# A change to a kernel

A Trainium2 kernel in Tile. Each change is traced through the code before it is run; then its result is given, and at the end why.

## The inputs

From the reference program:

~~~python
D_MODEL = 1024
BATCH = 1
SEQ = 512
DEPTH = 2
HEAD_DIM = 64
GRID_W = 64
BLOCK = 128
NA_HEADS = 8
NA_ROW_K = 8
NA_COL_K = 16
SW_Q_HEADS = 8
SW_KV_HEADS = 2
SW_WINDOW = 128
DIFF_HEADS = 4
N_BRANCH = 3
BRANCH_W = 512
D_FF = 2816
ROPE_THETA = 10000.0
EPS = 1e-6
NEG = -1e30
A_W = NA_HEADS * HEAD_DIM
B_QW = SW_Q_HEADS * HEAD_DIM
B_KVW = SW_KV_HEADS * HEAD_DIM
C_QKW = 2 * DIFF_HEADS * HEAD_DIM
C_VW = DIFF_HEADS * 2 * HEAD_DIM
SPLIT_SIZES = (A_W, A_W, A_W, B_QW, B_KVW, B_KVW, C_QKW, C_QKW, C_VW, N_BRANCH * D_MODEL)
IN_COLS = sum(SPLIT_SIZES)
kernel_name = "hybrid_natten_swa_diffattn_macaron_encoder"
_drawn_inputs = setup_inputs
def setup_inputs(seed: int = 0) -> dict:
    key = jax.random.key(seed)
    ks = jax.random.split(key, 24)
    L, D, F = DEPTH, D_MODEL, D_FF
    def nrm(k, shape, scale):
        return jax.random.normal(k, shape, jnp.float32) * scale
    def gain(k, n):
        return 1.0 + nrm(k, (L, n), 0.05)
    return {
        "x": nrm(ks[0], (BATCH, SEQ, D), 1.0),
        "ffn1_pre_g": gain(ks[1], D),
        "ffn1_w_gu": nrm(ks[2], (L, D, 2 * F), D ** -0.5),
        "ffn1_w_down": nrm(ks[3], (L, F, D), F ** -0.5),
        "ffn1_post_g": gain(ks[4], D),
        "mix_pre_g": gain(ks[5], D),
        "w_in": nrm(ks[6], (L, D, IN_COLS), D ** -0.5),
        "na_rpb": nrm(ks[7], (L, NA_HEADS, 2 * NA_ROW_K - 1, 2 * NA_COL_K - 1), 0.5),
        "sw_sink": nrm(ks[8], (L, SW_Q_HEADS), 1.0),
        "diff_lambda_q1": nrm(ks[9], (L, HEAD_DIM), 0.1),
        "diff_lambda_k1": nrm(ks[10], (L, HEAD_DIM), 0.1),
        "diff_lambda_q2": nrm(ks[11], (L, HEAD_DIM), 0.1),
        "diff_lambda_k2": nrm(ks[12], (L, HEAD_DIM), 0.1),
        "diff_subln_g": gain(ks[13], 2 * HEAD_DIM),
        "w_branch": nrm(ks[14], (L, N_BRANCH, BRANCH_W, D), BRANCH_W ** -0.5),
        "b_gate": nrm(ks[15], (L, N_BRANCH, D), 0.1),
        "w_out": nrm(ks[16], (L, D, D), D ** -0.5),
        "mix_post_g": gain(ks[17], D),
        "ffn2_pre_g": gain(ks[18], D),
        "ffn2_w_gu": nrm(ks[19], (L, D, 2 * F), D ** -0.5),
        "ffn2_w_down": nrm(ks[20], (L, F, D), F ** -0.5),
        "ffn2_post_g": gain(ks[21], D),
    }
def setup_inputs(seed=0):
    import zlib
    import numpy as np
    out = dict(_drawn_inputs(seed))
    spreads = {}
    factors = {'sw_sink': 8.0, 'diff_lambda_q1': 2.938, 'ffn2_post_g': 2.669}
    for name, (base, spread) in spreads.items():
        noise = np.random.default_rng([zlib.crc32(name.encode()), seed]).standard_normal(out[name].shape)
        drawn = base * np.exp(spread * noise) if base else spread * noise
        out[name] = __import__('jax').numpy.asarray(drawn.astype(out[name].dtype))
    for name, factor in factors.items():
        out[name] = (out[name] * factor).astype(out[name].dtype)
    return out
~~~

## The kernel

This version passes the check below. Parts that the changes do not touch are left out, as marked.

~~~python
import math
from contextlib import ExitStack
import numpy as np
import concourse.bass as bass
import concourse.tile as tile
from concourse import mybir
from concourse._compat import with_exitstack
F32 = mybir.dt.float32
F32R = mybir.dt.float32r
AF = mybir.ActivationFunctionType
ALU = mybir.AluOpType
AX = mybir.AxisListType
P = 128
L = 2
D = 1024
KD = D // P
T = 512
NT = T // P
FF = 2816
KF = FF // P
HALVES = (slice(0, T // 2), slice(T // 2, T))
WHOLE = slice(0, T)
EPS = 1e-6
NEG = -1e30
WB = 8
AHEAD = 2
# ... lines 27 to 29 left out
KS = 8
KP = KF - 2 * KS
# ... lines 32 to 35 left out
QA, KA, VA, QB, KB, VB, QC, KC, VC, GL = 0, 4, 8, 12, 16, 17, 18, 22, 26, 30
# ... lines 37 to 58 left out
ORDER = """
# ... lines 60 to 74 left out
    at = 1024
# ... lines 76 to 85 left out
    at = 0
# ... lines 87 to 94 left out
def encoder_kernel(ctx: ExitStack, tc: tile.TileContext, order, xT, wts, cols, rows, rpb, consts, tables, out):
    nc = tc.nc
    PSUM = bass.MemoryType.PSUM
    cp = ctx.enter_context(tc.tile_pool(name="cp", bufs=1))
    sb = ctx.enter_context(tc.tile_pool(name="sb", bufs=1))
    ps = ctx.enter_context(tc.tile_pool(name="ps", bufs=1, space=PSUM))
    dr = ctx.enter_context(tc.tile_pool(name="dr", bufs=1, space=bass.MemoryType.DRAM))
    phase = [None]
    BUFS = {"X": 6, "n": 2, "wr": 3, "wp": 4}
    ABUFS = {"f": {"t": 4, "x": 10}, "m": {"t": 5, "h": 4, "rr": 2, "tx": 5, "st": 16, "g": 10, "s": 2, "pt": 4}}
    PBUFS = {"mm": 4, "at": 3, "o": 1}
    def open_phase(kind):
        pool = ExitStack()
        phase[0] = (kind, pool.enter_context(tc.tile_pool(name=nm("ph"), bufs=1, reuse_waits="tile")))
# ... lines 109 to 111 left out
    def nm(s):
        serial[0] += 1
        return f"{s}{serial[0]}"
    def big(tag, dt=F32, shape=(P, T), name="v"):
        if tag in BUFS:
            return sb.tile(list(shape), dt, tag=tag, name=nm(name), bufs=BUFS[tag])
        kind, pool = phase[0]
        return pool.tile(list(shape), dt, tag=tag, name=nm(name), bufs=ABUFS[kind][tag])
    def small(tag, w=4, bufs=4):
        return sb.tile([P, w], F32, tag=tag, name=nm(tag), bufs=bufs)
    def bank(tag):
        return ps.tile([P, T], F32, tag=tag, name=nm(tag), bufs=PBUFS[tag])
    V, A, G, PE = nc.vector, nc.scalar, nc.gpsimd, nc.tensor
    def f(t):
        return t.bitcast(F32)
# ... lines 127 to 130 left out
    epst = cp.tile([P, 1], F32, tag="eps", name="eps")
# ... lines 132 to 136 left out
    ident = cons[:, 384:512]
# ... lines 138 to 140 left out
    HB = WB // 2
    stream = {"raw": [], "ready": [], "made": 0, "held": {}, "limit": 0, "stop": NTILES * 2, "later": [], "pace": 1, "eng": nc.scalar, "beside": []}
# ... lines 143 to 145 left out
    def holder(tag):
        return lambda: [big(tag, F32R, (P, HB, P), name="w") for _ in range(2)]
    def fetch(parts, eng=None):
        raw = sb.tile([P, WB, P], F32, tag="wr", name=nm("wr"), bufs=BUFS["wr"])
        src = wts[len(stream["raw"])].rearrange("p (a b) -> p a b", b=P)
        for c in range(0, WB, WB // parts):
            cs = slice(c, c + WB // parts)
            (eng or stream["eng"]).dma_start(raw[:, cs, :], src[:, cs, :])
        stream["raw"].append(raw)
    def ensure(n):
        while stream["made"] < min(n, stream["stop"]):
# ... lines 157 to 159 left out
            raw = stream["raw"][i // 2][:, i % 2 * HB : i % 2 * HB + HB, :]
# ... lines 161 to 168 left out
    def step():
        n = len(order)
        if n % HB == 0:
            upto = n // HB + 1 + AHEAD
            if n // HB < stream["limit"]:
                upto = min(upto, stream["limit"])
# ... lines 175 to 189 left out
    extra, down, sums = [], {}, {}
    def quarter(k, u):
        return KP + KS * (int(k[1]) - 1) + 2 * u, HB * (int(k[0]) - 1)
    for l in range(L):
        for which in (1, 2):
            name = f"ffn{which}_w_down"
            places = {(k, u): quarter(k, u) for k in ("11", "12", "21", "22") for u in range(KS // 2)}
            places.update({(f"n{n + 1}", u): (2 * u, HB * n) for n in range(2) for u in range(KP // 2)})
            for key, (r, c) in places.items():
                src = wts[(NSTREAM + len(extra)) // WB].rearrange("p (a b) -> p a b", a=2)
                extra.extend((name, l, r + i, c + n) for i in range(2) for n in range(HB))
# ... lines 201 to 214 stand in the diff
        mark = G.tensor_copy(small("mark", 1, 2), src)
        with tc.issue_after(mark.ins):
            for call in calls:
                call()
    G.memset(ones, 1.0)
    G.memset(epst, EPS)
    nc.scalar.dma_start(colt, cols)
    A.activation(dummy, ones[:, 0:1], AF.Copy)
    kept = []
    def first_loads(hT):
        def load(hs, *bs):
            for b in bs:
                nc.sync.dma_start(hT[:, b, hs], xT[b * P : (b + 1) * P, hs])
# ... lines 228 to 237 left out
        for _ in range(WARM):
            PE.matmul(warm[:, :P], ones, ones, start=True, stop=True)
        V.tensor_scalar(out=half, in0=colt, scalar1=0.5, scalar2=None, op0=ALU.mult)
    def mm3(acc, w, x, start, stop):
        if len(x[0].shape) == 3:
            acc = acc.rearrange("p (a b) -> p a b", a=2)
        PE.matmul(acc, w[0], x[0], start=start, stop=False)
        PE.matmul(acc, w[0], x[1], start=False, stop=False)
        PE.matmul(acc, w[1], x[0], start=False, stop=stop)
    def dense(blocks, X, tags=("mm",), i=None, accs=None, ws=None, midway=None, hooks={}):
        accs = accs or [bank(tags[n % len(tags)]) for n in range(len(blocks))]
        kept = []
# ... lines 250 to 260 left out
    def dense1(name, l, c, X, r0=0, tag="mm", midway=None):
        return dense([(name, l, r0, c)], X, (tag,), midway=midway)[0]
    def split(src, tag="a", scale=None, shape=(P, T)):
        hi = big(tag, F32R, shape, name="hi")
        lo = big(tag, F32R, shape, name="lo")
        if scale is None:
            A.activation(hi, src, AF.Copy)
            V.tensor_tensor(out=lo, in0=src, in1=f(hi), op=ALU.subtract)
        else:
            A.activation(hi, src, AF.Copy, scale=scale)
            V.scalar_tensor_tensor(out=lo, in0=src, scalar=scale, in1=f(hi), op0=ALU.mult, op1=ALU.subtract)
        return hi, lo
# ... lines 273 to 284 left out
        V.tensor_scalar(out=ms[:, :nt], in0=tot[:, :nt], scalar1=1.0 / n, scalar2=EPS, op0=ALU.mult, op1=ALU.add)
        A.activation(r[:, :nt], ms[:, :nt], AF.Sqrt)
        V.reciprocal(out=r[:, :nt], in_=r[:, :nt])
        return spread(r, nt)
    class Squares:
        def __init__(self):
            self.acc, self.seen = None, []
        def add(self, eng, src, cs):
            if cs not in self.seen and WHOLE not in self.seen:
                if self.acc is None:
                    self.acc = big("t", name="ss")
                self.seen.append(cs)
                A.activation(self.acc[:, cs], src, AF.Square)
                return
            sq = big("t", name="sq")
            A.activation(sq[:, cs], src, AF.Square)
# ... lines 301 to 313 stand in the diff
        dense(first, X, (), 1, accs, ws)
        return accs
    def firsts_of(l, phase):
        if phase == 1:
            return [("w_in", l, 0, c) for c in (QA, KA, VA)]
        gu = f"ffn{1 if phase == 0 else 2}_w_gu"
        return [(gu, l, 0, 0), (gu, l, 0, KF), (gu, l, 0, 1)]
    def ordered():
        return tc.manual_schedule(engines={PE.engine, A.engine, V.engine})
    class Operand:
        def __init__(self, raw):
            form = (P, 2, KD // 2, T // 2)
            def tiles(tag, dt, name):
                return [sb.tile(list(form), dt, tag=tag, name=nm(name), bufs=BUFS[tag]) for _ in range(2)]
            self.hi, self.lo = [], []
            for _ in range(2):
                for part in (self.hi, self.lo):
                    part.append(sb.tile(list(form), F32R, tag="X", name=nm("X"), bufs=BUFS["X"]))
            self.raw = tiles("n", F32, "n") if raw else None
# ... lines 333 to 340 stand in the diff
            for n, x in enumerate(factors):
                if x != 1.0:
# ... lines 343 to 349 stand in the diff
        def gain(self, halves, name, l):
            at = l * ROWW + ROWS + GAINS.index(name) * D
# ... lines 352 to 414 stand in the diff
        for l in range(L):
            lam_init = 0.8 - 0.6 * math.exp(-0.3 * l)
            e = small("lam", 2, 2)
            for i in range(2):
                pr = small("lampr", 64, 1)
                V.tensor_tensor(out=pr, in0=rowt[:, l, 128 * i : 128 * i + 64], in1=rowt[:, l, 128 * i + 64 : 128 * i + 128], op=ALU.mult)
                V.tensor_reduce(out=e[:, i : i + 1], in_=pr, axis=AX.X, op=ALU.add)
# ... lines 422 to 429 left out
    def ffn(l, which, X, accs):
        gu, dn = f"ffn{which}_w_gu", f"ffn{which}_w_down"
        HK, HT = KD // 2, T // 2
        pool = phase[0][1]
        first = X is None
        plain = 6 if first else 4
        def z(tag, dt=F32R, shape=(P, 2, T)):
            return pool.tile(list(shape), dt, tag=tag, name=nm(tag), bufs=1)
        def spare(tag):
            def take():
                t = z(tag, shape=(P, 2, HB, P))
                return t[:, 0], t[:, 1]
            return take
# ... lines 443 to 445 left out
        between = None
        if first:
            hT = z("a1", F32, (P, KD, T))
            first_loads(hT)
            X = Operand(False)
            def operand(i):
                for b in range(KD):
                    src = hT[:, b, HALVES[i]]
                    p, q = (t[:, i, :] for t in X.blocks[b])
                    A.activation(p, src, AF.Copy, scale=gcol(b))
                    V.scalar_tensor_tensor(out=q, in0=src, scalar=gcol(b), in1=f(p), op0=ALU.mult, op1=ALU.subtract)
            operand(0)
            rowt = z("lt4", F32).rearrange("p a b -> p (a b)")[:, : L * ROWS].rearrange("p (a b) -> p a b", a=L)
            nc.sync.dma_start(rowt, rows.rearrange("(a b) -> a b", a=L)[:, :ROWS].partition_broadcast(P))
# ... lines 460 to 467 stand in the diff
        def place(m):
            if m < KP:
                if m == 0:
                    few.append(z("ap", F32, (P, KP, T)))
                acts[m] = few[0][:, m, :]
            elif m < KP + KS:
                if m == KP:
                    low2[0] = z("a1", F32, (P, 2, KS, HT))
                    low2[1] = []
                acts[m] = low2[0][:, :, m - KP, :]
            else:
                k = m - KP - KS
                if k % HK == 0:
                    low2[1].append(sb.tile([P, 2, HK, HT], F32, tag="n", name=nm("a2"), bufs=BUFS["n"]))
                acts[m] = low2[1][k // HK][:, :, k % HK, :]
# ... lines 483 to 490 stand in the diff
                    t = sb.tile([P, 2, T], F32R, tag="wp", name=nm("part"), bufs=BUFS["wp"])
                    parts.append([t[:, 0, :], t[:, 1, :]])
                else:
                    parts.append([big("t", F32R, name="part") for _ in range(2)])
            for k in range(2):
                p, q, a = PH[u][k], PL[u][k], few[0][:, 2 * u + k, :]
                A.activation(p, a, AF.Copy)
                V.tensor_tensor(out=q, in0=a, in1=f(p), op=ALU.subtract)
# ... lines 499 to 511 left out
        hi, lo, raw = {}, {}, {}
# ... lines 513 to 526 left out
        raws, W = {}, {}
# ... lines 528 to 536 left out
        def sum13(g):
            W[g]["r13"] = sb.tile([P, 2, HB, P], F32, tag="wp", name=nm("r13"), bufs=BUFS["wp"])
            base = raws[g][1][:, 1].unsqueeze(1).to_broadcast([P, 2, HK, P])
# ... lines 540 to 584 left out
        if first:
# ... lines 586 to 593 left out
            own = [sb.tile([P, 2, HK, HT], F32R, tag="X", name=nm("X"), bufs=BUFS["X"]) for _ in range(2)]
# ... lines 595 to 600 left out
            def keep(tb):
                d = dr.tile([P, D], F32, tag="kept", name=nm("kept"), bufs=2 * NT)
                for i in range(2):
                    tp = bank("o")
                    for k in range(HB):
                        PE.transpose(tp[:, k * P : (k + 1) * P], hT[:, HB * i + k, tb * P : (tb + 1) * P], ident)
                    t = big("t", name="h")
                    A.activation(t, tp, AF.Copy)
                    nc.sync.dma_start(d[:, i * T : (i + 1) * T], t)
                kept.append(d)
# ... lines 611 to 632 left out
            )
        )
        if not first:
            u1 = dense1(gu, l, KF + 1, X.blocks, tag="at")
        finish(0, g0, u0)
# ... lines 638 to 644 stand in the diff
            divide("21", X.hi[1][:, 1], X.lo[1][:, 1])
        sum2(0)
        low13(0)
        high12(0)
        low12(0)
# ... lines 650 to 661 left out
        def product(acc, w, x, start, stop):
            for k in range(HK):
                ws, xs = (w[0][:, k, :], w[1][:, k, :]), (hi[x][:, k, :], lo[x][:, k, :])
                for n, (i, j) in enumerate(((0, 0), (0, 1), (1, 0))):
                    PE.matmul(
                        acc, ws[i], xs[j], start=start and k == n == 0, stop=stop and k == HK - 1 and n == 2,
                        skip_group_check=True,
                    )
# ... lines 670 to 712 left out
        def gated(g):
            m = plain + g
            t, v = groups[g]["t"], groups[g]["v"]
            if m >= KP:
                t, v = two(t), two(v)
            V.tensor_tensor(out=place(m), in0=t, in1=v, op=ALU.mult)
        UNITS, LAST = KS // 2, KP // 2
# ... lines 720 to 738 stand in the diff
                V.scalar_tensor_tensor(out=q, in0=src, scalar=-1.0, in1=f(h), op0=ALU.mult, op1=ALU.subtract)
# ... lines 740 to 753 stand in the diff
            ks = slice(HK * c, HK * c + HK)
            if k == "t":
                return tau[c]
            j = int(k[1]) - 1
            return low2[0][:, j, ks, :] if k[0] == "1" else low2[1][c][:, j]
        def cut(k, src, c):
            if c == 0:
                forms[k] = [sb.tile([P, KS, HT], F32R, tag="X", name=nm("f" + k), bufs=BUFS["X"]) for _ in range(2)]
            ks = slice(HK * c, HK * c + HK)
# ... lines 763 to 779 left out
        for g in range(count):
            more, last = g + 1 < count, g + 1 == count
# ... lines 782 to 821 left out
            if more:
                low12(g + 1)
                sum4(g + 1)
                fetches(g + 2)
                p5(g)
                high24(g + 1)
            if g == count - 3:
# ... lines 829 to 841 stand in the diff
        t3(1)
        a, c, e, d = [], [], [], []
        b = seeds
        kept_v = {}
        def tok(t, k, tb):
# ... lines 847 to 850 left out
        def seven(s, accs, start, stop, tbs=(0, 1)):
            kind, u = seq[s]
            w = wsplit[s]
            for k in range(2):
                for tb in tbs:
                    x = tuple(tok(t, 2 * u + k, tb) for t in forms[kind])
                    unit(
                        accs[tb], x, (w[0][:, k, :], w[1][:, k, :]), start and u == k == 0,
                        stop and u == UNITS - 1 and k == 1,
                    )
        def straight(s, lows, highs, fresh, ends):
            kind, u = seq[s]
            w = wsplit[s]
            for k in range(2):
                for tb in (2, 3, 0, 1):
                    x = tuple(t[u][k][:, tb * P : (tb + 1) * P] for t in (PH, PL))
                    acc = lows[tb] if tb < 2 else highs[tb - 2]
                    unit(
                        acc, x, (w[0][:, k, :], w[1][:, k, :]), fresh and tb > 1 and u == k == 0,
                        ends and tb > 1 and u == LAST - 1 and k == 1,
                    )
        def plus(name, accs):
            for i in range(2):
# ... lines 874 to 885 stand in the diff
            hN = z("a1", F32, (P, NT, 2, T))
            gains = [halves(z("ht1", F32))] + ([halves(z("lt1", F32))] if following else [])
            def value(tb, n):
                return kept_v[("v1", "v2")[n] + ("1", "2")[tb // 2]][:, tb % 2, :]
# ... lines 890 to 908 stand in the diff
        jobs = {}
        def job(kind, u, *calls):
            jobs.setdefault(base[kind] + u, []).extend(calls)
        job("1", 3, at(settle, 0))
        job("7", 0, seed_b, at(settle, 1))
        job("7", 3, at(settle, 2))
        job("7", 1, at(both, ndiff, "t", "t", "11"))
        job("7", 2, at(both, cut, "6", "t"))
        job("n2", 0, at(copies, "v22", "ht4", c))
        job("n2", 1, at(both, ndiff, "t", "t", "21"))
        job("n2", 2, at(both, cut, "4", "t"))
        job("6", 0, at(plus, "v22", d))
        job("6", 1, at(both, diff, "12", "11", "12"))
        job("6", 2, at(both, cut, "2", "21"))
        job("4", 0, at(copies, "v21", "lt4", a))
        job("4", 1, at(both, cut, "5", "12"))
# ... lines 925 to 940 stand in the diff
            if kind == "1":
                seven(s, a, True, False)
            elif kind == "7":
                forms["7"] = forms["3"]
                seven(s, c, True, False)
            elif kind == "n2":
# ... lines 947 to 951 left out
            elif kind == "4":
                seven(s, c, False, True)
            elif kind == "n1":
                if u == 0:
                    e.extend((bank("at"), bank("o")))
                straight(s, b, e, True, False)
            elif kind == "2":
                seven(s, b, False, True)
# ... lines 960 to 992 stand in the diff
        return hand[0].X, accs
    def perm(ap):
        return ap.rearrange("p (r j c) -> p j r c", r=8, j=4)
    def natural(ap):
        return ap.rearrange("p (j r c) -> p j r c", r=8, j=4)
    def stacks(x, both):
        hi, lo = split(x, "tx")
# ... lines 1000 to 1012 left out
    def turn(x, heads):
        tp = bank("at")
        for b in range(NT):
            PE.transpose(tp[:, b * P : (b + 1) * P], x[:, b * P : (b + 1) * P], ident)
        if heads == 2:
            v = [big("st", F32R, (P, 2, 2, P), name="v") for _ in range(2)]
            for g in range(2):
                src = tp[:, g * 256 : g * 256 + 256].rearrange("p (b h d) -> p b h d", b=2, h=2)
                vv = v[g].rearrange("p b h (e d) -> p b h e d", e=2)
                A.activation(vv[:, :, :, 0, :], src, AF.Copy)
                V.tensor_tensor(out=vv[:, :, :, 1, :], in0=src, in1=f(v[g]).rearrange("p b h (e d) -> p b h e d", e=2)[:, :, :, 0, :], op=ALU.subtract)
            return lambda j, s: v[j // 2][:, j % 2, s, :]
        return split(tp, "st")
    def softmax_pv(sq, sk, vof, bias, scale, sink, odst, oview):
        ss, nmx = [], small("nmx")
        sall, at = big("s", shape=(P, NT * T), name="s"), 0
        for i in range(NT):
# ... lines 1030 to 1037 left out
            V.tensor_tensor_reduce(
                out=s, in0=sp, in1=bias(i), scale=-1.0, scalar=3e38, op0=ALU.add, op1=ALU.min,
                accum_out=nmx[:, i : i + 1],
# ... lines 1041 to 1051 left out
        V.reciprocal(out=l, in_=l)
# ... lines 1053 to 1055 left out
        for j in range(NT):
            i0, i1 = window(j)
            n = (i1 - i0) * P
            tp = bank("at")[:, :n]
# ... lines 1060 to 1068 left out
        V.tensor_tensor(out=odst, in0=oview(op[0:64, :]), in1=oview(t), op=ALU.add)
    def rope(acc, cosR, sinR):
        raw = big("tx", name="raw")
        A.activation(raw, acc, AF.Copy)
        sh = big("tx", name="sh")
        for q in range(4):
            o = q ^ 1
            nc.sync.dma_start(sh[32 * q : 32 * q + 32], raw[32 * o : 32 * o + 32])
        x = big("tx", name="x")
        V.tensor_tensor(out=x, in0=acc, in1=cosR, op=ALU.mult)
        G.tensor_tensor(out=sh, in0=sh, in1=sinR, op=ALU.mult)
        V.tensor_tensor(out=x, in0=x, in1=sh, op=ALU.add)
# ... lines 1081 to 1088 stand in the diff
        masks = {}
        for dst, c0 in ((cosR, 0), (sinR, 512)):
            nc.sync.dma_start(dst, tables[:, c0 : c0 + T])
        for c0, n in ((0, 512), (512, 384)):
            m = big("g", name="mask")
# ... lines 1094 to 1096 left out
        def biases(hd):
            raw = big("g", name="braw")
# ... lines 1099 to 1114 left out
        def plain(acc, p, scale=1.0):
            x = big("tx", name="x")
            A.activation(natural(x) if p else x, perm(acc) if p else acc, AF.Copy, scale=scale)
            return x
# ... lines 1119 to 1122 left out
        oa = [sb.tile([P, 4, T], F32R, tag="X", name=nm("oa"), bufs=BUFS["X"]) for _ in range(2)]
# ... lines 1124 to 1229 left out
        held = {}
        def do(u):
            kind, i = u[:2], int(u[2:] or 0)
            if kind == "qa":
                if i == 0:
                    held[u] = qkv_a(*first)
                else:
                    early = second if i == 1 else []
                    late = [dense1(w, l, c + i, X) for c in (QA, KA, VA)[len(early) :]]
# ... lines 1239 to 1247 left out
            elif kind == "ab":
                attn_b(i, held.pop(f"qb{i}"), *held["kb"])
            elif kind == "ac":
                attn_c(*held.pop(f"qc{i}"))
            elif kind == "fc":
                finish_c(i)
            elif kind[0] == "g":
# ... lines 1255 to 1283 stand in the diff
        for k in range(KD):
            wq = wquad("w_out", l, k, 0)
            for tb in range(NT):
# ... lines 1287 to 1312 stand in the diff
            X, accs = ffn(l, 1, X, accs)
        with open_phase("m"):
            X, accs = mixer(l, X, accs)
        with open_phase("f"):
            X, accs = ffn(l, 2, X, accs)
    assert len(order) == NSTREAM, (len(order), NSTREAM)
    order.extend(extra)
    assert len(order) == NBLOCKS
def build(order):
# ... lines 1322 to 1332 left out
    args = [nc.dram_tensor(f"in_{n}_dram", s, F32, kind="ExternalInput").ap() for n, s in shapes.items()]
    args.append(nc.dram_tensor("out_0_dram", (D, T), F32, kind="ExternalOutput").ap())
# ... lines 1335 to 1363 left out
    order = []
# ... lines 1365 to 1367 left out
~~~

## The check

Each version is built for the chip and then run in the instruction-level simulator with its race detector on. The run must end, and the outputs must be finite and agree with the reference within bounds. A version can fail by a data race, a semaphore race, a deadlock, NaN or inf, wrong values, a read of memory that it has not written, or a refusal by the build. The simulator fills memory that was never written with NaN and refuses most reads of bytes that still belong to an earlier tile. Tile gives a tile its slot at its first write; tiles of one tag take their slots in the order in which the code first writes them, while other ready work may be reordered; a deadlock over slots is found when the kernel is built.

## Change 1, to the kernel above

~~~diff
--- before.py
+++ after.py
@@ -201,14 +201,14 @@
                 down[l, which, key] = src
     def sum_up(l, which):
         steps = []
-        def begin_sum(key, old, u):
-            t = dr.tile([P, 2, T], F32, tag="sum", name=nm("sum"), bufs=L * 2 * 4 * (KS // 2))
-            G.dma_start(t, down[l, which, (old, u)] if old == "21" else sums[l, which, (old, u)])
+        def begin_sum(key, u):
+            t = dr.tile([P, 2, T], F32, tag="sum", name=nm("sum"), bufs=L * 2 * 2 * (KS // 2))
+            G.dma_start(t, down[l, which, ("21", u)])
             sums[l, which, (key, u)] = t
         def add_to(key, more, u):
             G.dma_start(sums[l, which, (key, u)], down[l, which, (more, u)], accum_op=ALU.add, max_dma_last_dim=4096)
-        for key, old, more in (("s3", "21", "11"), ("s2", "s3", "22"), ("s1", "21", "22"), ("s4", "s2", "12")):
-            steps.extend((lambda key=key, old=old, u=u: begin_sum(key, old, u)) for u in range(KS // 2))
+        for key, more in (("s3", "11"), ("s1", "22")):
+            steps.extend((lambda key=key, u=u: begin_sum(key, u)) for u in range(KS // 2))
             steps.extend((lambda key=key, more=more, u=u: add_to(key, more, u)) for u in range(KS // 2))
         return steps
     def paced(calls, src):
@@ -301,13 +301,14 @@
             eng.tensor_tensor(out=self.acc[:, cs], in0=self.acc[:, cs], in1=sq[:, cs], op=ALU.add)
     def finish_rms(s, rB):
         V.tensor_copy(rB, inv_rms(s.acc, D, NT))
-    def begin(X, first, spare, tags, hooks=(), between=None):
+    def announce(first, spare):
         assert len(order) % HB == 0
         at = len(order) // HB
         stream["limit"] = at + len(first) * KD // HB
         held = range(at + BUFS["wp"], stream["limit"])
         stream["held"] = dict(zip(held, spare))
         assert len(held) <= len(spare)
+    def begin(X, first, tags, hooks=(), between=None):
         accs, ws = dense(first, X, tags, 0, hooks=dict(hooks))
         if between:
             between()
@@ -333,8 +334,8 @@
             h = KD // 2
             self.blocks = [(self.hi[k // h][:, :, k % h, :], self.lo[k // h][:, :, k % h, :]) for k in range(KD)]
     class Handover:
-        def __init__(self, l, post, factors, following, gains, hold, value, raw, tags):
-            self.tags = tags
+        def __init__(self, l, post, factors, following, gains, hold, value, raw, banks):
+            self.banks = banks
             self.following, self.value, self.X, self.raw = following, value, None, raw
             self.hold = hold
             self.g1 = self.gain(gains[0], post, l)
@@ -343,7 +344,7 @@
                     V.tensor_scalar(out=self.g1[n], in0=self.g1[n], scalar1=x, scalar2=None, op0=ALU.mult)
             if following:
                 self.g2 = self.gain(gains[1], *following)
-            self.ss = [small("sh", 2, 8) for _ in range(NT)]
+            self.sums = {}
             for tb in range(NT):
                 for n in range(2):
                     nc.sync.dma_start(hold(tb, n), kept[tb][:, n * T : (n + 1) * T])
@@ -352,63 +353,87 @@
             for n in range(2):
                 nc.sync.dma_start(halves[n], rows[at + n * T : at + (n + 1) * T].partition_broadcast(P))
             return halves
-        def take(self, tb, n, src):
+        def square(self, key, src):
             junk = big("t", name="junk")
-            A.activation(junk, src, AF.Square, accum_out=self.ss[tb][:, n : n + 1])
+            s = self.sums[key] = small("sh", 1, 24)
+            A.activation(junk, src, AF.Square, accum_out=s)
+        def part(self, key):
+            s = self.sums[key]
+            V.tensor_scalar(out=s, in0=s, scalar1=1.0 / D, scalar2=EPS, op0=ALU.mult, op1=ALU.add)
+        def root(self, early, late):
+            s = self.sums[late]
+            A.activation(s, s, AF.Sqrt, scale=1.0 / D, bias=self.sums[early])
+        def over(self, key):
+            s = self.sums[key]
+            V.reciprocal(out=s, in_=s)
+        def gained(self, tb, n, src):
             V.tensor_tensor(out=self.value(tb, n), in0=src, in1=self.g1[n], op=ALU.mult)
-        def rms(self, ss):
-            r = small("rh", 1, 8)
-            V.tensor_tensor(out=r, in0=ss[:, 0:1], in1=ss[:, 1:2], op=ALU.add)
-            A.activation(r, r, AF.Sqrt, scale=1.0 / D, bias=epst)
-            V.reciprocal(out=r, in_=r)
-            return r
-        def merge(self, tb):
-            r = self.rms(self.ss[tb])
-            s2 = small("sh", 2, 8)
+        def early(self, tb, n, src):
+            self.square(("y", tb, n), src)
+            self.gained(tb, n, src)
+            self.part(("y", tb, n))
+        def add(self, tb, n, r):
+            h = self.hold(tb, n)
+            V.scalar_tensor_tensor(out=h, in0=self.value(tb, n), scalar=self.sums[r], in1=h, op0=ALU.mult, op1=ALU.add)
+            if self.following:
+                self.square(("h", tb, n), h)
+        def keep(self, tb):
+            if self.following:
+                d = dr.tile([P, D], F32, tag="kept", name=nm("kept"), bufs=2 * NT)
+                for n in range(2):
+                    nc.sync.dma_start(d[:, n * T : (n + 1) * T], self.hold(tb, n))
+                kept[tb] = d
+        def norm(self, tb, n):
+            r = self.sums["h", tb, 1]
+            V.scalar_tensor_tensor(
+                out=self.value(tb, n), in0=self.hold(tb, n), scalar=r, in1=self.g2[n], op0=ALU.mult, op1=ALU.mult
+            )
+        def late(self, tb, n, src, *between):
+            between = list(between)
+            def more():
+                if between:
+                    between.pop(0)()
+            self.square(("y", tb, n), src)
+            self.root(("y", tb, 1 - n), ("y", tb, n))
+            self.gained(tb, n, src)
+            more()
+            self.over(("y", tb, n))
+            self.add(tb, 0, ("y", tb, n))
+            self.add(tb, 1, ("y", tb, n))
+            if self.following:
+                self.part(("h", tb, 0))
+                self.root(("h", tb, 0), ("h", tb, 1))
+                more()
+                self.over(("h", tb, 1))
+                for i in range(2):
+                    self.norm(tb, i)
+            self.keep(tb)
+        def turn(self, tb):
+            src = self.value if self.following else self.hold
             for n in range(2):
-                y, h = self.value(tb, n), self.hold(tb, n)
-                V.scalar_tensor_tensor(out=h, in0=y, scalar=r, in1=h, op0=ALU.mult, op1=ALU.add)
-                if self.following:
-                    junk = big("t", name="junk")
-                    A.activation(junk, h, AF.Square, accum_out=s2[:, n : n + 1])
-            if not self.following:
-                for n in range(2):
-                    tp = bank(self.tags[n])
-                    for k in range(HB):
-                        PE.transpose(tp[:, k * P : (k + 1) * P], self.hold(tb, n)[:, k * P : (k + 1) * P], ident)
-                    o = self.value(tb, n)
-                    (A.activation(o, tp, AF.Copy) if n else V.tensor_copy(o, tp))
-                    nc.sync.dma_start(
-                        out[n * T : (n + 1) * T, tb * P : (tb + 1) * P].rearrange("(k p) t -> p k t", p=P),
-                        o.rearrange("p (k t) -> p k t", k=HB),
-                    )
-                return
-            d = dr.tile([P, D], F32, tag="kept", name=nm("kept"), bufs=2 * NT)
-            for n in range(2):
-                nc.sync.dma_start(d[:, n * T : (n + 1) * T], self.hold(tb, n))
-            kept[tb] = d
-            r = self.rms(s2)
-            for n in range(2):
-                x = self.value(tb, n)
-                V.scalar_tensor_tensor(out=x, in0=self.hold(tb, n), scalar=r, in1=self.g2[n], op0=ALU.mult, op1=ALU.mult)
-        def turn(self, tb):
+                for k in range(HB):
+                    PE.transpose(self.banks[tb][n][:, k * P : (k + 1) * P], src(tb, n)[:, k * P : (k + 1) * P], ident)
+        def operand(self, tb):
             if self.X is None:
                 self.X = Operand(self.raw)
-            raws = []
             for n in range(2):
-                x = self.value(tb, n)
-                tp = bank(self.tags[n])
-                for k in range(HB):
-                    PE.transpose(tp[:, k * P : (k + 1) * P], x[:, k * P : (k + 1) * P], ident)
-                src = tp.rearrange("p (k t) -> p k t", k=HB)
+                src = self.banks[tb][n].rearrange("p (k t) -> p k t", k=HB)
                 ts = slice(tb % 2 * P, tb % 2 * P + P)
                 hi, lo = self.X.hi[n][:, tb // 2, :, ts], self.X.lo[n][:, tb // 2, :, ts]
                 A.activation(hi, src, AF.Copy)
                 V.tensor_tensor(out=lo, in0=src, in1=f(hi), op=ALU.subtract)
-                if self.raw:
-                    raws.append((self.X.raw[n][:, tb // 2, :, ts], src))
-            for o, src in raws:
-                A.activation(o, src, AF.Copy)
+        def plain(self, tb):
+            for n in range(2 if self.raw else 0):
+                src = self.banks[tb][n].rearrange("p (k t) -> p k t", k=HB)
+                A.activation(self.X.raw[n][:, tb // 2, :, tb % 2 * P : tb % 2 * P + P], src, AF.Copy)
+        def result(self, tb):
+            for n in range(2):
+                o, src = self.value(tb, n), self.banks[tb][n]
+                (A.activation(o, src, AF.Copy) if n else V.tensor_copy(o, src))
+                nc.sync.dma_start(
+                    out[n * T : (n + 1) * T, tb * P : (tb + 1) * P].rearrange("(k p) t -> p k t", p=P),
+                    o.rearrange("p (k t) -> p k t", k=HB),
+                )
     def pair(name, dt=F32R):
         return big("x", dt, (P, 2, T), name=name)
     def prepare(rowt):
@@ -460,8 +485,9 @@
             between = lambda: operand(1)
         if first:
             stream["stop"] = len(order) // HB + 4 * plain
-            accs = begin(X.blocks, firsts_of(l, 0), [spare("ht1"), spare("lt1")], ("mm", "at"), (), between)
-            stream["beside"] = sum_up(l, which)
+            announce(firsts_of(l, 0), [spare("ht1"), spare("lt1")])
+            accs = begin(X.blocks, firsts_of(l, 0), ("mm", "at"), (), between)
+        stream["beside"] = sum_up(l, which)
         g0, u0, g1 = accs
         acts, low2, few = {}, [None, None], []
         PH, PL = [], []
@@ -483,8 +509,8 @@
             return acts[m]
         def beside(src):
             if stream["beside"]:
-                paced(stream["beside"][:2], src)
-                del stream["beside"][:2]
+                paced(stream["beside"][:1], src)
+                del stream["beside"][:1]
         def settle(u):
             for parts in (PH, PL):
                 if u < 2:
@@ -638,7 +664,8 @@
         finish(1, g1, u1)
         for m in range(2, plain):
             finish(m, dense1(gu, l, m, X.blocks), dense1(gu, l, KF + m, X.blocks, tag="at"))
-            beside(acts[m][:, 0:1])
+            if m > 3:
+                beside(acts[m][:, 0:1])
         while later:
             later.pop(0)()
         if first:
@@ -720,19 +747,36 @@
         seq = [(k, u) for k in ("1", "7", "n2", "6", "4", "n1", "2", "5", "3") for u in range(LAST if k[0] == "n" else UNITS)]
         base = {k: next(i for i, s in enumerate(seq) if s[0] == k) for k, _ in seq}
         wraw, wsplit, forms = {}, {}, {}
-        done = {"load": 0, "prep": 0}
-        place_of = {"1": "11", "2": "12", "4": "22", "7": "s3", "6": "s2", "5": "s1", "3": "s4", "n1": "n1", "n2": "n2"}
-        def load(s):
-            kind, u = seq[s]
-            if s < UNITS:
+        done = {"prep": 0}
+        following = ("mix_pre_g", l) if which == 1 else ("ffn1_pre_g", l + 1) if l + 1 < L else None
+        place_of = {"1": "11", "2": "12", "4": "22", "7": "s3", "5": "s1", "n1": "n1", "n2": "n2"}
+        sigma, ring = [], []
+        def load(kind, u, slot="wr"):
+            s = base[kind] + u
+            if slot == "wr":
                 wraw[s] = sb.tile([P, 2, T], F32, tag="wr", name=nm("wr"), bufs=BUFS["wr"])
+            elif slot == "sum":
+                wraw[s] = z(("ht3", "lt3", "ht2", "lt2")[u], F32)
+                sigma.append(wraw[s])
             else:
-                wraw[s] = z(("ht3", "lt3", "ht2", "lt2")[s % 4], F32)
+                if not ring:
+                    ring.append(z("ap", F32, (P, KP, T)))
+                wraw[s] = ring[0][:, 2 * slot : 2 * slot + 2, :]
             key = place_of[kind], u
             nc.sync.dma_start(wraw[s], (sums if key[0][0] == "s" else down)[l, which, key])
+        then = {
+            0: ("1", 3), 1: ("n2", 0), 2: ("n2", 1), 3: ("n2", 2), 8: ("4", 0), 9: ("4", 1), 10: ("4", 2),
+            15: ("n1", 2), 16: ("2", 0), 17: ("2", 1), 18: ("2", 2, 0), 19: ("2", 3, 1), 20: ("5", 0, 2),
+            24: ("5", 1, 0), 25: ("5", 2, 1), 26: ("5", 3, 2),
+        }
         def prep(s):
             kind, u = seq[s]
-            src = wraw.pop(s)
+            if kind in "63":
+                src = sigma[u]
+            else:
+                src = wraw[s] if kind == "4" else wraw.pop(s)
+            if kind == "6":
+                V.tensor_tensor(out=src, in0=src, in1=wraw[base["4"] + u], op=ALU.add)
             h, q = pair("wh"), pair("wl")
             if kind == "n2":
                 A.activation(h, src, AF.Copy, scale=-1.0)
@@ -740,14 +784,15 @@
             else:
                 A.activation(h, src, AF.Copy)
                 V.tensor_tensor(out=q, in0=src, in1=f(h), op=ALU.subtract)
+            if kind == "2":
+                V.tensor_tensor(out=sigma[u], in0=sigma[u], in1=src, op=ALU.add)
             wsplit[s] = h, q
-        def loads(n):
-            while done["load"] < min(n, len(seq)):
-                load(done["load"])
-                done["load"] += 1
+            if s in then:
+                load(*then[s])
+            elif following and 21 <= s <= 23:
+                fetch(1, nc.sync)
         def preps(n):
             while done["prep"] < min(n, len(seq)):
-                loads(done["prep"] + 1)
                 prep(done["prep"])
                 done["prep"] += 1
         def chunk(k, c):
@@ -829,13 +874,15 @@
                 cut("1", "11", 0)
             if g == count - 2:
                 cut("1", "11", 1)
-                loads(3)
+                for u in range(3):
+                    load("1", u)
             if g:
                 beside(acts[plain + g - 1][:, 0, 0:1] if plain + g > KP else acts[plain + g - 1][:, 0:1])
         assert not stream["beside"]
         region = ordered()
         region.__enter__()
-        loads(6)
+        for u in range(UNITS):
+            load("7", u, "sum")
         p3(count - 1)
         silu1(count - 1)
         gated(count - 1)
@@ -874,12 +921,10 @@
                 t = kept_v[name][:, i, :]
                 V.tensor_tensor(out=t, in0=accs[i], in1=t, op=ALU.add)
         def copies(name, tag, accs):
-            if tag:
-                kept_v[name] = z(tag, F32)
+            kept_v[name] = z(tag, F32)
             for i in range(2):
                 A.activation(kept_v[name][:, i, :], accs[i], AF.Copy)
         hand = []
-        following = ("mix_pre_g", l) if which == 1 else ("ffn1_pre_g", l + 1) if l + 1 < L else None
         def halves(t):
             return [t[:, n, :] for n in range(2)]
         def open_hand():
@@ -890,19 +935,36 @@
             hand.append(
                 Handover(
                     l, f"ffn{which}_post_g", (-0.5, 0.5), following, gains, lambda tb, n: hN[:, tb, n, :], value,
-                    which == 2, ("mm", "mm"),
+                    which == 2 and following is not None, [c, e, c, e],
                 )
             )
+            kept_v["v11"], kept_v["v12"] = ring[0][:, 0:2, :], ring[0][:, 2:4, :]
+        def move_plain():
+            for i in range(2):
+                share, v = big("t", name="share"), kept_v["v22"][:, i, :]
+                A.activation(share, e[i], AF.Copy)
+                V.tensor_tensor(out=a[i], in0=a[i], in1=share, op=ALU.add)
+                V.tensor_tensor(out=v, in0=v, in1=share, op=ALU.subtract)
         def first_rows():
-            t = z("ap", F32, (P, KP, T))
-            kept_v["v11"], kept_v["v12"] = t[:, 0:2, :], t[:, 2:4, :]
+            H = hand[0]
             for tb in range(2):
-                hand[0].take(tb, 0, b[tb])
-        def second_rows():
-            plus("v22", a)
-            copies("v12", None, a)
-            for tb in (2, 3):
-                hand[0].take(tb, 1, kept_v["v22"][:, tb - 2, :])
+                H.square(("y", tb, 0), b[tb])
+                H.root(("y", tb, 1), ("y", tb, 0))
+            for tb in range(2):
+                H.gained(tb, 0, b[tb])
+            for tb in range(2):
+                H.over(("y", tb, 0))
+                for n in range(2):
+                    H.add(tb, n, ("y", tb, 0))
+                H.keep(tb)
+                if following:
+                    H.part(("h", tb, 0))
+                    H.root(("h", tb, 0), ("h", tb, 1))
+            if following:
+                for tb in range(2):
+                    H.over(("h", tb, 1))
+                    for n in range(2):
+                        H.norm(tb, n)
         def seed_b():
             for i in range(2):
                 A.activation(b[i], a[i], AF.Copy)
@@ -925,16 +987,27 @@
         job("4", 3, open_hand)
         job("n1", 0, at(plus, "v21", c))
         job("n1", 1, at(both, cut, "3x", "22"))
-        job("n1", 2, lambda: [hand[0].take(tb, 1, kept_v["v21"][:, tb, :]) for tb in range(2)])
+        job("n1", 2, lambda: [hand[0].early(tb, 1, kept_v["v21"][:, tb, :]) for tb in range(2)])
+        job("2", 0, move_plain)
         job("5", 0, first_rows)
-        job("5", 1, lambda: hand[0].merge(0))
-        job("5", 3, lambda: hand[0].merge(1))
-        job("3", 0, second_rows)
+        upto = {7: 11, 8: 12, 9: 13, 10: 14, 26: 30, 27: 30, 28: 30, 29: 32, 30: 32}
+        def more_weights(n):
+            if following:
+                ensure(stream["made"] + n)
         for s, (kind, u) in enumerate(seq):
             for call in jobs.get(s, ()):
                 call()
-            loads(s + 8)
-            preps(s + 5)
+            preps(upto.get(s, s + 5))
+            if s == base["n1"] + LAST - 1:
+                if following:
+                    if which == 2:
+                        stream["stop"] = len(order) // HB + 4 * 4
+                    announce(firsts_of(*((l, 1) if which == 1 else (l + 1, 0))), [spare("ht3"), spare("lt3")])
+            if 23 <= s < 26:
+                more_weights(1 if s < 25 else 2)
+            if s == base["7"] + UNITS - 1:
+                for slot, which_load in enumerate((("4", 3), ("n1", 0), ("n1", 1))):
+                    load(*which_load, slot)
             if s == 0:
                 a.extend(bank("mm") for _ in range(2))
                 c.extend(bank("mm") for _ in range(2))
@@ -960,33 +1033,47 @@
             elif kind == "5":
                 seven(s, a, False, True)
             elif kind == "3" and u == 0:
+                forms["3"] = forms["3x"]
+                H, v22 = hand[0], kept_v["v22"]
+                def add22_(i):
+                    V.tensor_tensor(out=v22[:, i, :], in0=a[i], in1=v22[:, i, :], op=ALU.add)
+                def evict(tb):
+                    (H.operand if following else H.result)(tb)
+                add22_(0)
                 preps(len(seq))
-                forms["3"] = forms["3x"]
-                stream["eng"] = nc.sync
-                turns = [lambda tb=tb: hand[0].turn(tb) for tb in range(NT)]
-                if following:
-                    ensure(stream["made"] + 2)
-                    turns[0]()
-                for tb in range(2):
-                    for i in range(UNITS):
-                        seven(s + i, e, False, True, (tb,))
-                        if following and tb == 0 and i == 1:
-                            turns[1]()
-                    t = kept_v["v12"][:, tb, :]
-                    V.tensor_tensor(out=t, in0=e[tb], in1=t, op=ALU.add)
-                    hand[0].take(2 + tb, 0, t)
-                    hand[0].merge(2 + tb)
-                    if following:
-                        ensure(stream["made"] + 1)
+                add22_(1)
+                H.turn(0)
+                H.early(2, 1, v22[:, 0, :])
+                evict(0)
+                H.early(3, 1, v22[:, 1, :])
+                more_weights(2)
+                H.plain(0)
+                for i in range(UNITS):
+                    seven(s + i, a, False, True, (0,))
+                H.turn(1)
+                H.late(2, 0, a[0], lambda: None, lambda: evict(1))
+                H.plain(1)
+                for i in range(UNITS):
+                    seven(s + i, a, False, True, (1,))
+                if not following:
+                    H.turn(2)
+                    evict(2)
+                    H.late(3, 0, a[1])
+                    H.turn(3)
+                    evict(3)
         if following:
-            def held():
-                t = pair("w").rearrange("p a (b c) -> p a b c", c=P)
-                return t[:, 0], t[:, 1]
-            if which == 2:
-                stream["stop"] = len(order) // HB + 4 * 4
+            stream["eng"] = nc.sync
+            def second_block():
+                H.turn(2)
+                H.late(3, 0, a[1], lambda: None, lambda: evict(2))
+                H.plain(2)
+            def last_block():
+                H.turn(3)
+                evict(3)
+                H.plain(3)
             accs = begin(
-                hand[0].X.blocks, firsts_of(*((l, 1) if which == 1 else (l + 1, 0))), [held, held], ("at", "mm"),
-                ((2, turns[2]), (KD - 1, turns[3])),
+                H.X.blocks, firsts_of(*((l, 1) if which == 1 else (l + 1, 0))), ("at", "at", "mm"),
+                ((1, second_block), (KD - 2, last_block)),
             )
         region.__exit__(None, None, None)
         stream["eng"] = nc.scalar
@@ -1081,8 +1168,6 @@
         return x
     def mixer(l, op, first):
         w, X = "w_in", op.blocks
-        todo = sum_up(l, 2) + (sum_up(l + 1, 1) if l + 1 < L else [])
-        todo_n = len(todo)
         second = [dense1(w, l, c + 1, X) for c in (QA, KA)[:SECOND]]
         cosR = big("rr", name="cosR")
         sinR = big("rr", name="sinR")
@@ -1255,29 +1340,22 @@
                 gates("abc".index(kind[1]), i)
             elif kind[0] == "y":
                 combine("abc".index(kind[1]), kind[1], i)
-        steps = ORDER.split()
-        for n, u in enumerate(steps):
+        for u in ORDER.split():
             do(u)
-            ready = []
-            while todo and len(todo) * (len(steps) - 10) > (len(steps) - 10 - n) * todo_n:
-                ready.append(todo.pop(0))
-            if ready:
-                paced(ready, f(stream["tile"][1])[:, 0, 0:1])
-        assert not todo
         M = [split(merged[m], "st", 0.5) for m in range(KD)]
         hN = [big("s", shape=(P, 2, 2, T), name="h") for _ in range(2)]
         ys = [[big(tag, name="y") for tag in ("h", "t")] for _ in range(NT)]
         gain = sb.tile([P, 4, T], F32, tag="X", name=nm("gain"), bufs=BUFS["X"])
         gains = [[gain[:, 2 * i + n, :] for n in range(2)] for i in range(2)]
-        hand = Handover(
+        accs = [bank("at") for _ in range(3)] + [bank("o")]
+        H = Handover(
             l, "mix_post_g", (1.0, 1.0), ("ffn2_pre_g", l), gains, lambda tb, n: hN[tb // 2][:, tb % 2, n, :],
-            lambda tb, n: ys[tb][n], True, ("o", "at"),
+            lambda tb, n: ys[tb][n], True, [accs[0:2], accs[2:4]] * 2,
         )
         at = len(order) // HB
         stream["held"] = {at + KD + i: holder(tag) for i, tag in enumerate(HOLD_OUT)}
         def rows_of(k, tb):
             return tuple(t[:, tb * P : (tb + 1) * P] for t in M[k])
-        accs = [bank("at") for _ in range(3)] + [bank("o")]
         region = ordered()
         region.__enter__()
         stream["eng"] = nc.sync
@@ -1287,26 +1365,44 @@
                 mm3(accs[tb], rows_of(k, tb), wq, k == 0, k == KD - 1)
             ensure(min(stream["made"] + 1, at + 2 * KD))
         ws = [wquad("w_out", l, k, HB) for k in range(KD)]
+        stream["stop"] = len(order) // HB + 4 * 4
+        announce(firsts_of(l, 2), [holder("pt"), holder("rr")])
         last = [bank("mm") for _ in range(NT)]
-        turns = [lambda tb=tb: hand.turn(tb) for tb in range(NT)]
+        def product(tb, ks):
+            for k in ks:
+                mm3(last[tb], rows_of(k, tb), ws[k], k == 0, k == KD - 1)
+        def weights(n):
+            ensure(min(stream["made"] + n, stream["limit"]))
+        product(0, range(KD))
         for tb in range(NT):
-            for k in range(KD):
-                mm3(last[tb], rows_of(k, tb), ws[k], k == 0, k == KD - 1)
-                if tb > 1 and k == KD // 2 - 1:
-                    turns[tb - 2]()
-            if tb == 0:
-                for i in range(NT):
-                    hand.take(i, 0, accs[i])
-            hand.take(tb, 1, last[tb])
-            hand.merge(tb)
-            ensure(at + 2 * KD + tb + 1)
-        stream["stop"] = len(order) // HB + 4 * 4
-        first = begin(
-            hand.X.blocks, firsts_of(l, 2), [holder("tx")] * 2, ("at", "mm"), ((2, turns[2]), (KD - 1, turns[3])),
-        )
+            H.early(tb, 0, accs[tb])
+        weights(1)
+        product(1, range(KD))
+        H.late(0, 1, last[0], lambda: weights(1), lambda: None)
+        weights(1)
+        product(2, range(KD // 2))
+        H.turn(0)
+        product(2, range(KD // 2, KD))
+        H.late(1, 1, last[1], lambda: H.operand(0), lambda: weights(1))
+        H.plain(0)
+        weights(1)
+        product(3, range(KD // 2))
+        H.turn(1)
+        product(3, range(KD // 2, KD))
+        H.late(2, 1, last[2], lambda: weights(1), lambda: H.operand(1))
+        H.plain(1)
+        def second_block():
+            H.turn(2)
+            H.late(3, 1, last[3], lambda: None, lambda: H.operand(2))
+            H.plain(2)
+        def last_block():
+            H.turn(3)
+            H.operand(3)
+            H.plain(3)
+        first = begin(H.X.blocks, firsts_of(l, 2), ("mm",), ((1, second_block), (KD - 2, last_block)))
         region.__exit__(None, None, None)
         stream["eng"] = nc.scalar
-        return hand.X, first
+        return H.X, first
     X = accs = None
     for l in range(L):
         with open_phase("f"):
~~~

### Trace

1. The diff, hunk by hunk:
- `sum_up`: keys `s3`, `s1` only; DRAM tag `sum`, bufs `L * 2 * 2 * (KS // 2)`.
- `announce` split out of `begin`; it sets `stream["limit"]` and `stream["held"]`.
- `Handover`: `banks` replaces `tags`; `take`/`rms`/`merge`/`turn` become `square`, `part`, `root`, `over`, `gained`, `early`, `add`, `keep`, `norm`, `late`, `turn`, `operand`, `plain`, `result`. Tag `sh` is now width 1, bufs 24.
- `ffn`: `sum_up` always runs; `beside` pops one step.
- Weight tail: `load` with slots `wr`, `sum` (`ht3`, `lt3`, `ht2`, `lt2`) and ring `ap`; table `then`.
- `move_plain`, new `first_rows`, new schedule for kind `3`, banks `[c, e, c, e]`.
- `mixer`: sums dropped, hand-over rescheduled on `accs` and `last`.

2. Do the sums finish before `assert not stream["beside"]`? Two keys with 4 begins and 4 adds give 16 steps. The last group is m = `plain + count - 1`, and KF = 22. With plain = 6, m = 4 and 5 give 2 calls, and g = 1..15 gives 15, so 17. With plain = 4, g = 1..17 gives 17. Both cover 16. The DRAM tag needs 2 x 2 x 2 x 4 = 32 tiles and has 32. This closes.

3. The algebra of the removed sums. `seq` has bases 1:0, 7:4, n2:8, 6:11, 4:15, n1:19, 2:22, 5:26, 3:30, with 34 units in all. `sigma[u]` is loaded with s3 = 21+11. Prep of `6` adds `wraw[base["4"] + u]` (22), giving the old s2. Prep of `2` adds 12, giving the old s4, which prep of `3` reads. Is `wraw[15..18]` present by preps 11..14? Entries 15 to 17 are loaded after preps 8, 9 and 10. Entry 18 is loaded at the end of s = 7, and `upto[7]` = 11 stops the preps at 10 before that. Prep 11 runs at s = 8. This closes.

4. Tag `wr`, three slots. Units (4,0), (4,1), (4,2) stay until preps 15, 16, 17; then (n1,2), (2,0), (2,1) replace them. Those are read at preps 21, 22, 23, and each of these is followed by `fetch(1, nc.sync)`. None of these loads precedes the last read of the slot it needs.

5. Ring `ap`. Slot 0 holds (4,3), then (2,2) after prep 18, then (5,1) after prep 24. Slot 1 holds (n1,0), (2,3) after 19, (5,2) after 25. Slot 2 holds (n1,1), (5,0) after 20, (5,3) after 26. Each preceding prep reads the slot that is refilled. Could `v11` and `v12`, which alias slots 0 and 1, be overwritten while raw weights wait there? The first write is `H.gained(tb, 0, b[tb])` in `first_rows`, at s = 26. Preps run to 26 at s = 22, to 27 at s = 23, to 28 at s = 24 and to 29 at s = 25. All `5` weights are already split. This closes.

6. Held tiles `ht3` and `lt3` share tags with `sigma[0]` and `sigma[1]`. `more_weights` makes 1 + 1 + 2 = 4 tiles at s = 23..25, which fit the four `wp` slots. The other two follow `preps(len(seq))` through `more_weights(2)`, after preps 30 and 31 have read sigma. This closes.

7. `move_plain`: a gains e, and v22 loses e. At kind `3`, `add22_` adds a back, so v22 receives the old a; a then takes product 3 and ends as the old v12. V writes `a[i]` and matmuls without start follow. The Trainium skill's PSUM page says VectorE writes leave `has_written` alone, and the start of kind `1` set those bits, so the adds accumulate. Kind `3` continues after a stop; that page says `last_mm` has no observable effect. The body of `unit` is left out.

8. Banks. `[c, e, c, e]` stores list references, and e is empty at s = 18; `e.extend((bank("at"), bank("o")))` mutates the same list at s = 19, before `turn(1)`. For `begin` with tags at, at, mm, b's two `at` banks are last read in `first_rows`, and `a[0]` is last read in `late(2, ...)`. Three banks are free before `second_block`. In the mixer, three `mm` banks are needed while only `last[3]` is pending. This closes.

9. Statistics. `root` computes sqrt(late/D + early), where `part` turned early into early/D + EPS. For tb 0 and 1, `early` handles n = 1 and `first_rows` handles n = 0; for tb 2 and 3, the roles are early n = 1 and late n = 0. One hand-over uses at most 16 `sh` tiles of 24. Values are kept.

10. Does every block tb reach its consumer? With `following` set: `evict(0)` is direct; `evict(1)` is the second callback of `H.late(2, 0, a[0], lambda: None, lambda: evict(1))`; `evict(2)` is in `second_block`; `evict(3)` is in `last_block`. `late` calls `more()` once after `self.gained(tb, n, src)`, and once more between `self.root(("h", tb, 0), ("h", tb, 1))` and `self.over(("h", tb, 1))`. Both callbacks run.

11. The last feed-forward: l = 1, which = 2, and `l + 1 < L` is 2 < 2, false, so `following` is None. The second `more()` stands inside `if self.following:`. The first call pops `lambda: None`. `lambda: evict(1)` stays in the local list and is dropped when `late` returns. Could another line evict block 1? The `if not following:` block calls `evict(2)` and `evict(3)`, and `evict(0)` came earlier. `H.plain(1)` loops over `range(2 if self.raw else 0)`, and raw is false here. The `if following:` block is skipped. So `H.result(1)` is never called.

12. Consequence. `result` is the only printed writer of `out`, to `out[n * T : (n + 1) * T, tb * P : (tb + 1) * P]`. Blocks 0, 2 and 3 are stored. Columns 128..255 are not written in any of the 1024 rows. The transposes of `turn(1)` into e have no reader, so no wait is left hanging and no unwritten byte is read on chip. The removed `merge` stored the result for each tb itself when `not self.following`. The simulator fills unwritten memory with NaN, so that quarter of the output is not finite.

13. Mixer callbacks: `following` is always `("ffn2_pre_g", l)`, so `operand(0)`, `operand(1)` and `operand(2)` inside `late` all run, and `operand(3)` runs in `last_block`. No second fault appears there.

14. Weighing: the slots, rings, banks and algebra of the printed lines hold. The dropped `evict(1)` is certain on every schedule and raises nothing in the build. The forecast is a run that ends with output columns 128 to 255 still NaN. Wrong finite values would be the alternative only if the output buffer started at some finite number.

Verdict before the run: it produces NaN or inf (chance of passing: 3 in 100).

### Result

The version produced NaN or inf.

~~~text
output 0 (1, 512, 1024): relative error nan (under 2e-2 is asked for); farthest at (0, 128, 0): nan for -3.600022792816162; 131072 of 524288 elements are not finite
~~~

## Trying a fix

Step 11 found it. The message's 131072 elements are 128 tokens times 1024 columns, and its farthest point, token 128, begins block 1, whose `evict(1)` was dropped. The call belongs in `if not following:`, before `H.turn(3)` refills the banks `e`.

~~~diff
--- before.py
+++ after.py
@@ -1057,4 +1057,5 @@
                     seven(s + i, a, False, True, (1,))
                 if not following:
+                    evict(1)
                     H.turn(2)
                     evict(2)
~~~

`H.result(1)` now copies both banks of `e` and stores the 128 missing tokens, while hand-overs with `following` keep their callback and run it once. No tile is added. `turn(1)` comes before the copies in program order, and `turn(3)` after them, so the ordered engines gain no cyclic wait. The message counts only one block as not finite; wrong finite values elsewhere could still be hidden, but the traced algebra makes that less likely. Chance of passing: 90 in 100.

The patched version passed the check.

The run confirms that block 1 lacked only its eviction and that no second fault fails this check; the patched version was not run on a chip. The patch cures the fault: the missing stores are issued before the banks are refilled. The unused `lambda: evict(1)` is still passed and dropped without `following`. The same guarded call directly after `H.late(2, ...)` would be another place. The change is kept whole.

## Why change 1 failed

Each `more()` runs at most one callback, so a call that hands over two needs two reachable `more()` calls for both to run. The rule comes from the code of `late`; the checker's stated fill of unwritten memory makes the missing store show as NaN.

Before the change, `merge` itself stored each block under `if not self.following:`, so no store was a callback of its own. A chip would be harmed too: by the code a quarter of `out` is never stored, and would keep whatever it held (not run).

The trace in hindsight. Steps 11 and 12 decided it, and both hold: the predicted region is the one that the message reports. Step 4 states the three `fetch(1, nc.sync)` calls without their condition: by `elif following and 21 <= s <= 23:` none of them runs in the last feed-forward, which leaves those slots without a refill and does not weaken its closure.

At least three closures rest partly on unprinted lines, among them the value of `count` in step 2, the body of `unit` in step 7 (noted there), and the banks behind `b = seeds` in step 8. The patched version adds only one call of `evict(1)`. Its pass supports the trace's closures on slots, ring, sums and banks under this check.

To carry over. When a refactor hands required work to a helper as callbacks, count the callbacks consumed on each branch, here with and without `following`, and confirm that each required call runs on every branch, here that every output block is stored on the last layer's path.
